# A change to a kernel

A Trainium2 kernel in raw Bass. Each change is traced through the code before it is run; then its result is given, and at the end why.

## The inputs

From the reference program:

~~~python
D_MODEL = 1024
BATCH = 1
SEQ = 256
DEPTH = 2
CHUNK = 64
Q_BLOCK = 128
RMS_EPS = 1e-6
LN_EPS = 1e-5
ROPE_THETA = 500000.0
ROPE_FRACTION = 4
DIFF_HEADS = D_MODEL // 256
DIFF_HEAD_DIM = 64
DIFF_WIDTH = DIFF_HEADS * 2 * DIFF_HEAD_DIM
CONV_CHANNELS = D_MODEL - DIFF_WIDTH
CONV_WIDTH = 31
SSM_CHANNELS = D_MODEL // 4
SSM_GROUP = 16
SSM_GROUPS = SSM_CHANNELS // SSM_GROUP
SSM_STATE = 64
DT_MIN = 1e-3
DT_MAX = 1e-1
MLA_V_DIM = 128
MLA_HEADS = (D_MODEL - SSM_CHANNELS) // MLA_V_DIM
MLA_NOPE_DIM = 128
MLA_ROPE_DIM = 64
MLA_Q_RANK = D_MODEL // 4
MLA_KV_RANK = D_MODEL // 8
MLA_ROPE_THETA = 10000.0
D_FF = -(-8 * D_MODEL // (3 * 256)) * 256
EVEN_IN = 3 * DIFF_WIDTH + 2 * CONV_CHANNELS
ODD_IN = SSM_CHANNELS + MLA_Q_RANK + MLA_KV_RANK + MLA_ROPE_DIM
GRID_W = 64
CTX_LEN = 256
HEAD_DIM = 64
NA_HEADS = 8
NA_WIN_H = 8
NA_WIN_W = 16
GQA_Q_HEADS = 8
GQA_KV_HEADS = 2
GQA_REP = GQA_Q_HEADS // GQA_KV_HEADS
NA_WIDTH = NA_HEADS * HEAD_DIM
EPS = 1e-6
def setup_inputs(seed=0):
    out = dict(first_inputs(seed))
    for name, value in second_inputs(seed + 1).items():
        if name != "x":
            out[name + "_2"] = value
    return out
def setup_inputs(seed=0):
    import zlib
    import numpy as np
    out = dict(_drawn_inputs(seed))
    spreads = {}
    factors = {'l0_mix_post': 2.814,
     'l0_subln': 3.302,
     'l0_conv_ln_g': 3.852,
     'l0_conv_ln_b': 3.678,
     'l0_ffn_pre': 3.1,
     'l0_ffn_post': 4.4,
     'l1_mix_pre': 4.204,
     'l1_mix_post': 5.059,
     'l1_a_re': 8.0,
     'l1_a_im': 2.829,
     'l1_log_dt': 3.027,
     'l1_b_re': 4.218,
     'l1_b_im': 3.778,
     'l1_c_re': 3.853,
     'l1_c_im': 4.103,
     'l1_b_glu': 8.0,
     'l1_q_norm': 8.0,
     'l1_kv_norm': 5.542,
     'l1_ffn_pre': 4.02,
     'l1_ffn_post': 6.093,
     'b_mod_2': 5.56,
     'norm1_2': 8.0,
     'na_rpb_2': 8.0,
     'q_gain_2': 8.0,
     'k_gain_2': 8.0,
     'norm2_2': 5.361,
     'final_norm_2': 2.82}
    for name, (base, spread) in spreads.items():
        noise = np.random.default_rng([zlib.crc32(name.encode()), seed]).standard_normal(out[name].shape)
        drawn = base * np.exp(spread * noise) if base else spread * noise
        out[name] = __import__('jax').numpy.asarray(drawn.astype(out[name].dtype))
    for name, factor in factors.items():
        out[name] = (out[name] * factor).astype(out[name].dtype)
    return out
~~~

## The kernel

This version passes the check below. Parts that the changes do not touch are left out, as marked.

~~~python
from contextlib import ExitStack
import numpy as np
import concourse.bass as bass
from concourse import mybir
F32 = mybir.dt.float32
F32R = mybir.dt.float32r
I32 = mybir.dt.int32
ALU = mybir.AluOpType
ACT = mybir.ActivationFunctionType
AX_X = mybir.AxisListType.X
P = 128
D = 1024
SEQ = 256
TT = SEQ // P
KD = D // P
FF = -(-8 * D // (3 * 256)) * 256
HALF = 1024
RING = 6
# ... lines 19 to 21 left out
DN_CH = GU_W // P
# ... lines 23 to 29 left out
RPB_R, RPB_C = 15, 31
CTX, XS = 0, 1
# ... lines 32 to 41 left out
    at, out = 0, {}
# ... lines 43 to 76 left out
def lay_out(x):
# ... lines 78 to 102 left out
    return {
        "vecs": np.ascontiguousarray(np.concatenate([v[n] for n, _ in VEC], 1)),
        "rows": np.concatenate([np.asarray(r[n], f).reshape(1, -1) for n, _ in ROW], 1),
# ... lines 106 to 114 left out
    }
WEIGHTS = ["l0_w_in", "l0_w_out", "l0_w_gate", "l0_w_up", "l0_w_down", "l1_w_in", "l1_w_glu", "l1_w_uq", "l1_w_ukv",
           "l1_w_out", "l1_w_gate", "l1_w_up", "l1_w_down", "w_mod_2", "w_in_2", "w_pa_2", "w_pb_2", "w_o_2",
           "w_ffn_in_2", "w_ffn_out_2"]
class Plan:
# ... lines 120 to 128 stand in the diff
            col = at[n] if at else col
            step = min(rows, {512: 2, 256: 4, 192: 4, 384: 2}[width])
            parts = []
            for k in range(0, rows, step):
                self.source[self.count] = (w, k, step, col, width)
                parts.append((self.count, k, step))
                self.count += 1
# ... lines 136 to 144 stand in the diff
        self.source[name] = (gate, up, down)
        self.count += FF_CH
    def modulation(self, name, l, w, n):
        self.order.append(name)
        self.first[name] = self.count
# ... lines 150 to 156 left out
    def split(self, end):
        return end - sum(j < end for j in self.whole)
    def end(self, name):
        at = self.order.index(name) + 1
        return self.first[self.order[at]] if at < len(self.order) else self.count
def build(nc, a, out):
    plan = Plan()
    w_in2, w_mod = a["w_in_2"], a["w_mod_2"]
    plan.gemm("in0", a["l0_w_in"], [512] * 5)
    for name, n in (("mod0_scores", 4), ("mod0_rows", 4), ("mod0_values", 4), ("mod0_conv", 30)):
        plan.modulation(name, 0, w_mod[0], n)
    plan.gemm("out0", a["l0_w_out"], [512] * 2)
# ... lines 169 to 171 left out
    plan.gemm("in1", a["l1_w_in"], [512, 192])
    plan.modulation("mod1_lat", 1, w_mod[1], 3)
    plan.gemm("uq", a["l1_w_uq"], [384] * 3)
    plan.gemm("ukv", a["l1_w_ukv"], [512] * 3)
# ... lines 176 to 180 left out
    plan.gemm("out1", a["l1_w_out"], [512] * 2)
    plan.modulation("mod1_norm", 1, w_mod[1], 7)
    assert plan.mod_taken == [48, 48]
    plan.ffn("ffn1", a["l1_w_gate"], a["l1_w_up"], a["l1_w_down"])
# ... lines 185 to 193 stand in the diff
        f_in = a["w_ffn_in_2"][l]
        plan.ffn(f"ffn_{n}", f_in[:, 0:FF], f_in[:, FF:2 * FF], a["w_ffn_out_2"][l])
    FFNS = [n for n in plan.order if n.startswith("ffn")]
    split_at, n_split = {}, 0
    for n, pairs in (("mix0", 4), ("out0", 4), ("ffn0", 4), ("mix1", 4), ("lat1", 2), ("out1", 1), ("ffn1", 4),
                     ("mix_c0", 4), ("m_c0", 4), ("ffn_c0", 4), ("mix_x0", 4), ("m_x0", 4), ("ffn_x0", 4),
                     ("mix_c1", 4), ("mix_x1", 4), ("m_x1", 4), ("ffn_x1", 4)):
        split_at[n] = n_split
        n_split += pairs
    NORMS = ["mix0", "ffn0", "mix1", "ffn1", "mix_c0", "ffn_c0", "mix_x0", "ffn_x0", "mix_c1", "mix_x1", "ffn_x1"]
    norm_no = {n: i for i, n in enumerate(NORMS)}
    RES = ["out0", "ffn0", "out1", "ffn1", "o_c0", "ffn_c0", "o_x0", "ffn_x0", "o_x1", "ffn_x1"]
# ... lines 206 to 211 stand in the diff
        unit_at[n] = n_units
        n_units += u
    head_at = {n: u // 2 for n, u in unit_at.items()}
    y_at = {"mla": 0, "c0": MH, "x0": MH + 8, "x1": MH + 16}
    qt_at = {"c0": 0, "x0": 7, "c1": 14, "x1": 17}
    with ExitStack() as stack:
        def sb(name, shape, dt=F32, st=stack):
            return st.enter_context(nc.sbuf_tensor(name, shape, dt))
        def sem(name):
            return stack.enter_context(nc.semaphore(name))
# ... lines 222 to 224 left out
        X = sb("X", [P, TT, D])
        Y = sb("Y", [P, TT, D])
        xh = sb("xh", [P, KD, SEQ], F32R)
        xl = sb("xl", [P, KD, SEQ], F32R)
# ... lines 229 to 242 left out
        C = extra[:, :].rearrange("p (t d) -> p t d", t=TT)
        used = {}
        def view(phase, *shape, at=None):
            n = int(np.prod(shape))
            at = used.get(phase, 0) if at is None else at
# ... lines 248 to 257 left out
        qk = Y
# ... lines 259 to 285 left out
        uT1 = Y[:, :, MH * MN:]
        pT1 = view("l1", 2, 2, SEQ, at=proj_at)
        k1 = Y[:, :, 0:MH * MN]
# ... lines 289 to 293 left out
        wglu = Y[:, 0, 0:512].rearrange("p (k n) -> p k n", k=2)
        gates = view("b2", TT, 2 * D)
# ... lines 296 to 301 left out
        kT, vv = [None, None], [None, None]
        gkT, gv = [None, None], [None, None]
        for s in (CTX, XS):
            kT[s], vv[s] = view("b2", 4, SEQ), view("b2", TT, 512)
# ... lines 306 to 311 stand in the diff
        sg2, h2 = view("b2", TT, GU_W, at=pT_at), view("b2", TT, GU_W, at=pT_at + TT * GU_W)
        bank = [stack.enter_context(nc.psum_tensor(f"bank{i}", [P, 512], F32)) for i in range(8)]
        scratch, modbank = bank[6], bank[7]
        accb = [[bank[0], bank[1]], [bank[2], bank[3]]]
        gub = [bank[4], bank[5]]
        def C_(name):
            return con[:, CCOL[name][0]:CCOL[name][1]]
        def V_(name, k=None):
            s, e = VCOL[name]
            return vec[:, s:e] if k is None else vec[:, s + k:s + k + 1]
# ... lines 322 to 337 left out
        sumsq, std, rstd, sumsq4, spare = scalars(TT), scalars(TT), scalars(TT), scalars(4), scalars(1)
# ... lines 339 to 354 left out
        norm_ss, norm_std, norm_xn = sem("norm_ss"), sem("norm_std"), sem("norm_xn")
        norm_tr, norm_xt, xt_split = sem("norm_tr"), sem("norm_xt"), sem("xt_split")
        evac = sem("evac")
        y_half, res_ss, res_sum, res_std, res_done = (sem(n) for n in ("y_half", "res_ss", "res_sum", "res_std", "res_done"))
        silu_ready, h_ready, hid_tr, hid_split = sem("silu_ready"), sem("h_ready"), sem("hid_tr"), sem("hid_split")
        dve_step, act_step = sem("dve_step"), sem("act_step")
# ... lines 361 to 372 left out
        at_sc, at_max, at_exp, at_p, at_tr, at_ev, at_pv, at_y = (
            sem(n) for n in ("at_sc", "at_max", "at_exp", "at_p", "at_tr", "at_ev", "at_pv", "at_y"))
        scale_set, bias_set, g_sq, g_std, qkv_ready, qt_tr, qt_ev = (
            sem(n) for n in ("scale_set", "bias_set", "g_sq", "g_std", "qkv_ready", "qt_tr", "qt_ev"))
# ... lines 377 to 387 stand in the diff
        @block.sync
        def _(sp):
            sp.dma_start(X[:, 0, :], a["x"][0:P, :]).then_inc(x_in, 16)
            sp.dma_start(X[:, 1, :], a["x"][P:SEQ, :]).then_inc(x_in, 16)
# ... lines 392 to 398 left out
            def load(j):
                w, k, rows, col, width = plan.source[j]
                slot_free(j)
                dst = raw[:, j % RING, 0:rows * width].rearrange("p (k n) -> p k n", k=rows)
                src = w[k * P:(k + rows) * P, col:col + width].rearrange("(k p) n -> p k n", p=P)
                if rows > 1:
                    h = rows // 2
                    parts = [(dst[:, 0:h], src[:, 0:h]), (dst[:, h:], src[:, h:])]
                else:
                    h = width // 2
                    parts = [(dst[:, :, 0:h], src[:, :, 0:h]), (dst[:, :, h:], src[:, :, h:])]
                for d, s in parts:
                    sp.dma_start(d, s).then_inc(raw_loaded[j % RING], 16)
            def load_gu(slot, gate, up, c, col):
                dst = raw[:, slot, :].rearrange("p (k n) -> p k n", k=2)
                for w, at in ((gate, 0), (up, GU_W)):
                    sp.dma_start(dst[:, :, at:at + GU_W],
# ... lines 416 to 443 left out
            def load_bias(l):
                sp.wait_ge(xt_split, split_at["m_c0" if l == 0 else "m_x0"] + 4)
                for h in range(NAH):
                    for half, dr in ((0, 5), (1, 4)):
                        at = (l * NAH + h) * RPB_R * RPB_C + dr * RPB_C + RPB_C // 2 - 63
                        src = bass.AP(a["rpb"].tensor, at, [[1, 64], [RPB_C, 6], [1, 64]])
                        sp.dma_start(bias[64 * half:64 * half + 64, h, :, :], src).then_inc(bias_in, 16)
# ... lines 451 to 453 left out
            for name in plan.order:
                if name == "in1":
                    sp.wait_ge(res_done, TT)
# ... lines 457 to 460 left out
                if name.startswith("ffn"):
                    load_ffn(name, load_ctx if name == "ffn1" else None)
                else:
                    for j in range(plan.first[name], plan.end(name)):
                        load(j)
                        if j == 2:
                            sp.dma_start(row[:, :], a["rows"].broadcast_to([P, NR])).then_inc(row_in, 16)
# ... lines 468 to 470 left out
            sp.wait_ge(xt_split, n_split)
            sp.dma_start(fgain, a["post"][4:5, :].broadcast_to([P, D])).then_inc(fgain_in, 16)
            for t in range(TT):
                sp.wait_ge(fin, t + 1)
                sp.dma_start(out[t * P:(t + 1) * P, :], Y[:, t, :]).then_inc(out_stored, 16)
# ... lines 476 to 498 left out
        def _(act):
            at = [0]
            def hi_until(end):
                for j in range(at[0], min(end, plan.count)):
                    if j in plan.whole:
                        continue
                    s = j % RING
                    n = size(j) if j in plan.source else HALF
                    act.wait_ge(raw_loaded[s], 32 * (j // RING + 1))
                    if j >= RING:
                        act.wait_ge(chunk_used, j - RING + 1)
                    nc.scalar.activation(wh[:, s, 0:n], raw[:, s, 0:n], ACT.Copy).then_inc(hi_ready, 1)
                at[0] = max(at[0], end)
# ... lines 512 to 523 left out
            def row_norm(name, src, scale, shift, ready, meanwhile=lambda: None):
                n = norm_no[name]
                prepare_roots()
                for t in range(TT):
                    ready(t)
                    if TT * n + t:
                        act.wait_ge(norm_ss, TT * n + t)
                    nc.scalar.activation(xf.rearrange("p a b -> p (a b)"), src[:, t, :], ACT.Square,
                                         accum_out=sumsq[:, t:t + 1]).then_inc(norm_ss, 1)
                    act.wait_ge(norm_ss, TT * n + t + 1)
                    nc.scalar.activation(std[:, t:t + 1], sumsq[:, t:t + 1], ACT.Sqrt, scale=1.0 / D, bias=eps6)\
                      .then_inc(norm_std, 1)
                meanwhile()
                banks = turn_banks(name)
                for pair in range(KD // 2):
                    act.wait_ge(norm_tr, 4 * n + pair + 1)
                    if pair >= 2:
                        act.wait_ge(xt_split, split_at[name] + pair - 1)
                    for k in (2 * pair, 2 * pair + 1):
                        c = 256 * (k % 2)
                        nc.scalar.activation(xf[:, pair % 2, c:c + 256], banks[pair][:, c:c + 256], ACT.Identity,
                                             scale=scale(k), bias=shift(k)).then_inc(norm_xt, 1)
# ... lines 546 to 572 left out
            def post_ffn(name, next_gain):
                hi_until(plan.end(name) + RING - 2)
                prepare_roots()
                act.wait_ge(chunk_used, plan.end(name))
                for n in range(2):
                    post_squares(name, n, accb[n])
                post_roots(name, next_gain)
            def residual_done(name, t):
                act.wait_ge(res_done, TT * res_no[name] + t + 1)
# ... lines 582 to 611 left out
            row_norm("mix0", X, lambda k: V_("l0_mix_pre", k), lambda k: zero, lambda t: act.wait_ge(x_in, 16 * TT),
# ... lines 613 to 622 left out
            act.wait_ge(evac, plan.tile_no["in0"] + 5)
# ... lines 624 to 639 left out
            for qb in range(2):
# ... lines 641 to 643 left out
                for i in range(2 * DHEADS):
                    b = (bank[4 + i // per], bank[i // per])[qb]
# ... lines 646 to 650 left out
            nc.scalar.activation(w0T, bank[4][:, :].rearrange("p (a b) -> p a b", a=DHEADS), ACT.Copy).then_inc(wt_ev, 1)
            act.wait_ge(wt_tr, 2)
            for b in range(2):
                nc.scalar.activation(w1T[:, 4 * b:4 * b + 4, :], bank[b][:, :].rearrange("p (a b) -> p a b", a=4),
# ... lines 655 to 668 left out
            row_norm("ffn0", X, lambda k: V_("l0_ffn_pre", k), lambda k: zero, lambda t: residual_done("out0", t),
                     lambda: hi_until(plan.first["ffn0"] + 2))
            ffn("ffn0", sg1)
            post_ffn("ffn0", 2)
            row_norm("mix1", X, lambda k: V_("l1_mix_pre", k), lambda k: zero, lambda t: residual_done("ffn0", t),
                     lambda: hi_until(plan.first["in1"] + 2))
            tail("in1")
            act.wait_ge(evac, plan.tile_no["in1"] + 2)
# ... lines 677 to 680 left out
            for k in range(3):
                nc.scalar.activation(xf[:, k // 2, 256 * (k % 2):256 * (k % 2) + 256],
                                     bank[k // 2][:, 256 * (k % 2):256 * (k % 2) + 256], ACT.Identity,
# ... lines 684 to 687 left out
            for b in range(8):
                act.wait_ge(mla_tr, b + 1)
                two = bank[b % 6][:, :].rearrange("p (a b) -> p a b", a=2)
# ... lines 691 to 696 left out
                else:
                    nc.scalar.activation(qrT[:, 2, :], bank[1][:, 0:256], ACT.Copy).then_inc(mla_ev, 1)
                    ins = nc.scalar.activation(krT, bank[1][:, 256:512], ACT.Copy)
                ins.then_inc(mla_ev, 1)
            act.dma_start(wglu, a["l1_w_glu"].rearrange("(k p) n -> p k n", p=P)).then_inc(glu_in, 16)
            def softmax(name, n_units, keys, p_ring, p_slots, pT, kcs):
                u0 = unit_at[name]
                def exps(u):
# ... lines 705 to 708 left out
                    nc.scalar.activation(p_ring[:, u % p_slots, 0:keys(u)], bank[u % 3][:, 0:keys(u)], ACT.Exp,
# ... lines 710 to 712 left out
                for u in range(n_units):
# ... lines 714 to 720 left out
                    nc.scalar.activation(pT[:, h % 2, 0:n, (u % 2) * P:(u % 2) * P + P],
                                         bank[3 + u % 2][:, 0:n * P].rearrange("p (a b) -> p a b", a=n), ACT.Copy)\
# ... lines 723 to 729 left out
            for c in range(SSM_T):
                nc.scalar.activation(yv[:, 256 * c:256 * c + 256], scratch[:, 256 * c:256 * c + 256], ACT.Sigmoid,
                                     bias=V_("b_glu", c)).then_inc(z_sig, 1)
            post_gemm("out1", 3)
# ... lines 734 to 740 stand in the diff
                act.wait_ge(scale_set, norm_no[name] - 3)
                row_norm(name, (C, X)[s], lambda k: nscale[:, k:k + 1], lambda k: mod_col(l, shift, k, s), ready)
            def evac_qk(name, s):
                for b, dst in enumerate(qk_banks(name, s)):
                    q = qt_at[name] + b
                    act.wait_ge(qt_tr, q + 1)
                    nc.scalar.activation(dst, bank[b % 6][:, :].rearrange("p (a b) -> p a b", a=2), ACT.Copy)\
                      .then_inc(qt_ev, 1)
            def evac_in(name, s):
                n = ("c0", "x0", "c1", "x1").index(name)
                act.wait_ge(g_sq, n + 1)
                nc.scalar.activation(gsd, gsq, ACT.Sqrt, scale=1.0 / HD, bias=eps6).then_inc(g_std, 1)
# ... lines 753 to 758 stand in the diff
                    evac_qk(name, s)
                    hi_until(plan.end("in_c1") + RING)
                    return
                hi_until(plan.tiles[f"in_{name}"][5][2][0][0] + RING - 2)
                evac_in(name, s)
                ahead_tile = plan.end(f"in_{name}") + RING - 2
                hi_until(ahead_tile)
                n = ("c0", "x0", "x1").index(name)
                act.wait_ge(evac, plan.tile_no[f"in_{name}"] + 9)
                for t in range(TT):
                    nc.scalar.activation(gates[:, t, :], gates[:, t, :], ACT.Sigmoid).then_inc(gate_sig, 1)
                evac_qk(name, s)
                hi_until(plan.end(f"in_{name}") + RING)
                keys = SEQ if s == CTX else 2 * SEQ
                softmax(name, 2 * (NAH + GQH), lambda u: keys, p2, 2, pT2, lambda u: keys // P)
                tail(f"pb_{name}")
                for pair in range(4):
                    act.wait_ge(m_tr, 4 * n + pair + 1)
                    if pair >= 2:
                        act.wait_ge(xt_split, split_at[f"m_{name}"] + pair - 1)
                    nc.scalar.activation(xf[:, pair % 2, :], turn_banks(f"m_{name}")[pair][:, :], ACT.Copy).then_inc(m_ev, 1)
                tail(f"o_{name}")
                mod_norm(f"ffn_{name}", s, l, 3, lambda t: residual_done(f"o_{name}", t))
                ffn(f"ffn_{name}", sg2)
                tail(f"ffn_{name}")
            half_block(CTX, 0, lambda t: act.wait_ge(ctx_in, 16))
            half_block(XS, 0, lambda t: residual_done("ffn1", t))
            half_block(CTX, 1, lambda t: residual_done("ffn_c0", t))
            half_block(XS, 1, lambda t: residual_done("ffn_x0", t))
# ... lines 788 to 796 left out
        def _(dve):
# ... lines 798 to 803 left out
                dve.wait_ge(dve_step, steps[0] - back)
            def split(k, n, src, done):
                h = xh[:, k:k + n, :]
                shaped = src.rearrange("p (a b) -> p a b", a=n)
# ... lines 808 to 823 stand in the diff
                tile_done(name, i)
                width = plan.tiles[name][i][1]
                for t, b in enumerate(pair_of(name, i)):
                    ins = put(t, b[:, 0:width])
                    ins.then_inc(evac, 1) if t == TT - 1 else step(ins)
            def post_products(name, n, banks):
                r = 4 * res_no[name] + 2 * n
                for i, t in enumerate((1, 0)):
                    if t == 0:
                        dve.wait_ge(res_ss, r + 1)
                    v.tensor_tensor(Y[:, t, 512 * n:512 * n + 512], banks[t][:, :], gain[:, 512 * n:512 * n + 512], ALU.mult)\
                     .then_inc(y_half, 1)
            def post_add(name):
                r = res_no[name]
                for t in range(TT):
                    dve.wait_ge(res_ss, 4 * r + 3 + t)
                    v.tensor_tensor(sumsq[:, t:t + 1], sumsq4[:, t:t + 1], sumsq4[:, 2 + t:3 + t], ALU.add).then_inc(res_sum, 1)
                dve.wait_ge(y_half, 4 * r + 4)
                for t in range(TT):
                    dve.wait_ge(res_std, TT * r + t + 1)
                    step(v.reciprocal(rstd[:, t:t + 1], std[:, t:t + 1]))
                    settle()
                    v.scalar_tensor_tensor(out=X[:, t, :], in0=Y[:, t, :], scalar=rstd[:, t:t + 1], in1=X[:, t, :],
                                           op0=ALU.mult, op1=ALU.add).then_inc(res_done, 1)
            def post_gemm(name):
                dve.wait_ge(gain_in, 16 * (res_no[name] + 1))
                for n in range(2):
                    tile_done(name, n)
                    post_products(name, n, pair_of(name, n))
# ... lines 853 to 855 left out
            def post_ffn(name):
                dve.wait_ge(gain_in, 16 * (res_no[name] + 1))
                dve.wait_ge(chunk_used, plan.end(name))
                for n in range(2):
                    post_products(name, n, accb[n])
                post_add(name)
            def ffn(name, sg, h):
                f = FFNS.index(name)
                def hidden(i):
# ... lines 865 to 868 left out
                    src = scratch[:, :].rearrange("p (a b) -> p a b", a=DN_CH)
                    v.tensor_copy(hh[:, :, :], src).then_inc(hid_split, 1)
                    dve.wait_ge(hid_split, i * 2 + (2 * f * FF_STEPS + 1))
                    v.tensor_tensor(hl[:, :, :], src, words(hh)[:, :, :], ALU.subtract).then_inc(hid_split, 1)
# ... lines 873 to 887 left out
            row_norm("mix0", X)
            dve.wait_ge(row_in, 16)
            for i, (q, k) in enumerate((("lq1", "lk1"), ("lq2", "lk2"))):
                v.tensor_tensor_reduce(R_(q), R_(q), R_(k), 1.0, 0.0, ALU.mult, ALU.add, lamp[:, i:i + 1]).then_inc(lam_p, 1)
# ... lines 892 to 901 left out
            for part in (6.28125, 0.0019350051879882812, float(2 * np.pi - 6.28125 - 0.0019350051879882812)):
                settle()
                step(v.scalar_tensor_tensor(out=th, in0=kf, scalar=-part, in1=th, op0=ALU.mult, op1=ALU.add))
# ... lines 905 to 909 left out
            step(v.tensor_scalar(lam, lam, -0.2, None, ALU.add))
# ... lines 911 to 915 left out
            step(v.tensor_scalar(cs, cs, -2.0, 1.0, ALU.mult, ALU.add))
            step(v.tensor_tensor(den, den, t8b, ALU.add))
# ... lines 918 to 924 left out
            step(v.tensor_scalar(cs, cs, -1.0, None, ALU.add))
# ... lines 926 to 945 left out
            v.tensor_tensor(bbar[1], bbar[1], ptmp[1], ALU.add).then_inc(b_bar, 1)
# ... lines 947 to 967 left out
            dve.wait_ge(evac, plan.tile_no["in0"] + 2)
# ... lines 969 to 991 left out
            dve.wait_ge(evac, plan.tile_no["in0"] + 5)
# ... lines 993 to 1020 left out
            for qb in range(2):
# ... lines 1022 to 1029 left out
                v.tensor_reduce(osq[:, 4 * qb:4 * qb + 4], sq, AX_X, ALU.add).then_inc(o_sq, 1)
# ... lines 1031 to 1065 left out
            for pair in range(2):
                dve.wait_ge(conv_z, 2 * pair + 2)
                split(4 + 2 * pair, 2, yc[:, 2 * pair:2 * pair + 2, :].rearrange("p a b -> p (a b)"), xt_split)
            def modulation(l):
                rows = xf[0:24, 1, :]
                dve.wait_ge(chunk_used, plan.mod_end[l])
                dve.wait_ge(xt_split, split_at[f"ffn{l}"] + 4)
                v.tensor_copy(rows, modbank[0:24, :]).then_inc(mod_row, 1)
                dve.wait_ge(mod_tr, l + 1)
                bm = V_("b_mod").rearrange("p (l c n) -> p l c n", l=2, c=4)[:, l]
                for c in range(4):
                    src = modbank[:, 24 * c:24 * c + 24].rearrange("p (n s) -> p n s", s=2)
                    v.tensor_tensor(mod[:, l, c], src, spread(bm[:, c].unsqueeze(2), 12, 2), ALU.add).then_inc(mod_ready, 1)
# ... lines 1079 to 1087 left out
            dve.wait_ge(evac, plan.tile_no["in1"] + 2)
# ... lines 1089 to 1103 left out
            split(0, 2, xf[:, 0, :], xt_split)
            dve.wait_ge(lat_ev, 3)
            split(2, 1, xf[:, 1, 0:256], xt_split)
            dve.wait_ge(xt_split, split_at["lat1"] + 2)
# ... lines 1108 to 1110 left out
            dve.wait_ge(evac, plan.tile_no["uq"] + 3)
# ... lines 1112 to 1128 left out
            dve.wait_ge(evac, plan.tile_no["ukv"] + 3)
            settle()
            v.engine_nop().then_inc(mla_rope, 1)
            def softmax(name, n_units, keys, p_ring, p_slots, per_chunk, first_chunk):
                u0 = unit_at[name]
                def top(u):
                    g = u0 + u
                    dve.wait_ge(at_sc, g + 1)
                    v.tensor_reduce(nmax[:, g % 4:g % 4 + 1], bank[u % 3][:, 0:keys(u)], AX_X, ALU.max, negate=True)\
                     .then_inc(at_max, 1)
                def output(c):
                    dve.wait_ge(at_pv, head_at[name] + per_chunk * (c + 1))
                    split(first_chunk + c, 1, bank[5 + c % 2][:, 0:SEQ], at_y)
# ... lines 1142 to 1158 left out
            for j in range(SSM_J):
                dve.wait_ge(bu_done, j + 1)
                b = bank[j % 3]
# ... lines 1162 to 1170 left out
                step(v.tensor_tensor(rot[:, 0, 0:SEQ], rot[:, 0, 0:SEQ], rot[:, 1, 0:SEQ], ALU.add))
# ... lines 1172 to 1174 left out
                for i in range(2):
                    step(v.tensor_tensor_scan(rot[:, 1, SEQ * i:SEQ * i + SEQ], decay, rot[:, 0, SEQ * i:SEQ * i + SEQ], 0.0,
                                              ALU.mult, ALU.add))
# ... lines 1178 to 1190 left out
            for c in range(SSM_T):
                ins = v.scalar_tensor_tensor(out=zz[:, 0, 256 * c:256 * c + 256], in0=uT1[:, c, :], scalar=V_("d_skip", c),
                                             in1=scratch[:, 256 * c:256 * c + 256], op0=ALU.mult, op1=ALU.add)
                ins.then_inc(y_skip, 1) if c == SSM_T - 1 else step(ins)
            dve.wait_ge(z_sig, SSM_T)
            step(v.tensor_tensor(zz[:, 0, :], zz[:, 0, :], zz[:, 1, :], ALU.mult))
            settle()
            split(0, 2, zz[:, 0, :], xt_split)
            post_gemm("out1")
# ... lines 1200 to 1206 stand in the diff
                return x.rearrange("p (a b) -> p a b", a=2)
            def scaled_norm(name, s, l, which):
                g = V_(f"norm{1 if which == 1 else 2}_{l}")
                v.scalar_tensor_tensor(out=as24(nscale), in0=mod_cols(l, which, s), scalar=1.0, in1=as24(g),
                                       op0=ALU.add, op1=ALU.mult).then_inc(scale_set, 1)
                row_norm(name, (C, X)[s])
# ... lines 1213 to 1217 left out
            def gate_spread(name, dst):
                dve.wait_ge(gate_mm, gate_no[name] + 1)
                for i, b in enumerate((scratch, modbank)):
                    v.tensor_copy(dst[:, 512 * i:512 * i + 512], b[:, :]).then_inc(gate_set, 1)
            def gated_gemm(name, dst):
                dve.wait_ge(gate_set, 2 * gate_no[name] + 2)
                for n in range(2):
                    tile_done(name, n)
                    half = slice(512 * n, 512 * n + 512)
                    for t, b in enumerate(pair_of(name, n)):
                        step(v.tensor_tensor(Y[:, t, half], b[:, :], gain[:, half], ALU.mult))
                        settle()
                        ins = v.tensor_tensor(dst[:, t, half], dst[:, t, half], Y[:, t, half], ALU.add)
                        ins.then_inc(res_done, 1) if n == 1 else step(ins)
                    v.engine_nop().then_inc(evac, 1)
            def gated_ffn(name, dst):
                dve.wait_ge(gate_set, 2 * gate_no[name] + 2)
                dve.wait_ge(chunk_used, plan.end(name))
                for t in range(TT):
                    for n in range(2):
                        half = slice(512 * n, 512 * n + 512)
                        step(v.tensor_tensor(Y[:, t, half], accb[n][t][:, :], gain2[:, half], ALU.mult))
                    settle()
                    v.tensor_tensor(dst[:, t, :], dst[:, t, :], Y[:, t, :], ALU.add).then_inc(res_done, 1)
            def head_norm(name, s, l, first):
                n = ("c0", "x0", "c1", "x1").index(name)
# ... lines 1244 to 1248 left out
                for t in range(TT):
                    step(v.tensor_tensor(sq, xs_[t], xs_[t], ALU.mult))
                    settle()
                    ins = v.tensor_reduce(gsq[:, cols[t]], sq, AX_X, ALU.add)
# ... lines 1253 to 1258 left out
                for t in range(TT):
# ... lines 1260 to 1269 left out
                    if s == XS:
# ... lines 1271 to 1273 left out
                        rotate(pairs[:, :, :, 0], pairs[:, :, :, 1], c, sn_, ta, tb, step)
                        settle()
                    for g in range(GKV):
                        step(v.tensor_copy(kdup[:, t, P * g:P * g + P].rearrange("p (two d) -> p two d", two=2),
# ... lines 1278 to 1287 stand in the diff
                    def put(t, p):
                        if what == 0:
                            return v.tensor_scalar(Y[:, t, 0:512], p, float(HD) ** -0.5, None, ALU.mult)
                        if what == 1:
                            return v.tensor_copy(Y[:, t, 512:], p)
# ... lines 1293 to 1299 left out
                        return v.tensor_copy(gates[:, t, 512 * (what - 5):512 * (what - 4)], p)
                    take(job, i, put)
                    if what == 4:
                        dve.wait_ge(evac, plan.tile_no[job] + i + 1)
                        settle()
                        next(norm)
# ... lines 1306 to 1312 stand in the diff
                    rows = bias.rearrange("p h d u -> p (h d) u")
                    v.tensor_tensor(rows, rows, spread(C_("colmask").unsqueeze(1), NAH * 6, 64), ALU.add).then_inc(bias_set, 1)
                dve.wait_ge(evac, plan.tile_no[job] + 9)
                keys = SEQ if s == CTX else 2 * SEQ
# ... lines 1317 to 1321 left out
                for branch, b in enumerate(("pa", "pb")):
                    for i in range(2):
                        to = (m2, Y)[branch]
                        take(f"{b}_{name}", i,
                             lambda t, p: v.tensor_tensor(to[:, t, 512 * i:512 * i + 512], p,
                                                          gates[:, t, D * branch + 512 * i:D * branch + 512 * i + 512], ALU.mult))
                dve.wait_ge(evac, plan.tile_no[f"pb_{name}"] + 2)
                settle()
                for t in range(TT):
                    v.tensor_tensor(m2[:, t, :], m2[:, t, :], Y[:, t, :], ALU.add).then_inc(m_ready, 1)
                gate_spread(f"o_{name}", gain)
                gate_diagonal(f"ffn_{name}", s, l, 5)
                for pair in range(4):
                    dve.wait_ge(m_ev, 4 * n + pair + 1)
                    split(2 * pair, 2, xf[:, pair % 2, :], xt_split)
                dst = (C, X)[s]
                gate_spread(f"ffn_{name}", gain2)
                gated_gemm(f"o_{name}", dst)
# ... lines 1340 to 1351 stand in the diff
            settle()
            for t in range(TT):
                v.scalar_tensor_tensor(out=Y[:, t, :], in0=X[:, t, :], scalar=rstd[:, t:t + 1], in1=fgain, op0=ALU.mult,
                                       op1=ALU.mult).then_inc(fin, 1)
        @block.tensor
        def _(pe):
# ... lines 1358 to 1361 left out
            def product(dst, x_hi, x_lo, w_hi, w_lo, first, last):
                mm(dst, x_hi, w_hi, start=first, stop=False, skip_group_check=True)
                mm(dst, x_lo, w_hi, start=False, stop=False, skip_group_check=True)
                return mm(dst, x_hi, w_lo, start=False, stop=last, skip_group_check=True)
            def x_ready(name, pairs=4):
                pe.wait_ge(xt_split, split_at[name] + pairs)
            def column_tile(name, i, shift=0, x_name=None):
                q = plan.tile_no[name] + i
                if q >= 3:
                    pe.wait_ge(evac, q - 2)
                _, width, parts = plan.tiles[name][i]
# ... lines 1373 to 1379 stand in the diff
                        first, last = k == 0, j == parts[-1][0] and r == rows - 1
# ... lines 1381 to 1391 stand in the diff
                    w, k0, rows, col, width = plan.source[j]
                    n = col // width
                    c = slice(22 - 2 * n, 22 - 2 * n + P)
                    pe.wait_ge(raw_loaded[j % RING], 32 * (j // RING + 1))
                    for r in range(rows):
                        k = k0 + r
                        ins = mm(modbank[:, :], cw[:, k, c], raw[:, j % RING, r * width:(r + 1) * width],
# ... lines 1399 to 1405 left out
            def turn(b, src, done):
                for i in range(2):
                    for t in range(TT):
                        ins = tr(b[:, 256 * i + P * t:256 * i + P * t + P], src(i, t), ident)
                ins.then_inc(done, 1)
# ... lines 1411 to 1418 stand in the diff
                    more = 0 if i is None else i * RING
                    if f + step:
                        pe.wait_ge(h_ready, (0 if i is None else i * TT) + TT * (f * FF_STEPS + step))
                    for c in range(GU_CH):
                        pe.wait_ge(hi_ready, more + plan.split(j + c + 1))
                        pe.wait_ge(lo_ready, more + plan.split(j + c + 1))
                        if x_name:
                            x_ready(x_name, c + 1)
                        s = (j + c) % RING
                        for r in range(2):
                            k = 2 * c + r
                            w = slice(r * 512, r * 512 + 512)
                            for t in range(TT):
                                x = slice(t * P, t * P + P)
                                ins = product(gub[t][:, :], xh[:, k, x], xl[:, k, x], wh[:, s, w], wl[:, s, w],
                                              k == 0, k == KD - 1)
                        ins.then_inc(chunk_used, 1)
                def hidden_turn(i=None, step=0):
                    pe.wait_ge(h_ready, (0 if i is None else i * TT) + TT * (f * FF_STEPS + step + 1))
                    if f + step:
                        pe.wait_ge(hid_split, (0 if i is None else i * 2) + 2 * (f * FF_STEPS + step))
                    turn(scratch, lambda c, t: h[:, t, c * P:c * P + P], hid_tr)
                def down(j, i=None, step=0, first=False, last=False):
                    more = 0 if i is None else i * RING
                    pe.wait_ge(hid_split, (0 if i is None else i * 2) + 2 * (f * FF_STEPS + step + 1))
                    for c in range(DN_CH):
# ... lines 1445 to 1447 left out
                        for n in range(2):
                            w = slice(n * 512, n * 512 + 512)
                            for t in range(TT):
                                x = slice(t * P, t * P + P)
                                ins = product(accb[n][t][:, :], hh[:, c, x], hl[:, c, x], wh[:, s, w], wl[:, s, w],
                                              first and c == 0, last and c == DN_CH - 1)
                        ins.then_inc(chunk_used, 1)
                gate_up(j0, x_name=name)
# ... lines 1456 to 1466 left out
            def softmax(name, n_units, scores, p_ring, p_slots, pT, kcs, weighted, per_chunk):
# ... lines 1468 to 1470 left out
                def score(u):
                    if u >= 3:
                        pe.wait_ge(at_exp, u0 + u - 2)
                    scores(u, bank[u % 3]).then_inc(at_sc, 1)
                def value(h):
# ... lines 1476 to 1479 left out
                    weighted(h, bank[5 + c % 2], pT[:, h % 2]).then_inc(at_pv, 1)
                score(0)
                score(1)
                for u in range(n_units):
# ... lines 1484 to 1488 left out
                    for kc in range(kcs(u)):
                        ins = tr(bank[3 + u % 2][:, kc * P:kc * P + P], p_ring[:, u % p_slots, kc * P:kc * P + P], ident)
# ... lines 1491 to 1496 left out
            gemm("in0", x_name="mix0")
            pe.wait_ge(evac, plan.tile_no["in0"] + 5)
            pe.wait_ge(rope_done, TT)
            for b in range(4):
                turn(bank[b], lambda i, t: qk[:, t, (2 * b + i) * P:(2 * b + i + 1) * P], qk_tr)
            pe.wait_ge(glu_done, 1)
            for b in range(2):
                if b:
                    pe.wait_ge(u_ev, b)
                turn(scratch, lambda i, t: u0[:, t, (2 * b + i) * P:(2 * b + i + 1) * P], u_tr)
            pe.wait_ge(b_bar, 2)
            pe.wait_ge(u_ev, 2)
            for b in range(4):
                if b:
                    pe.wait_ge(b_ev, 2 * b)
                turn(scratch, lambda i, t: bbar[i][:, 2 * b + t, :], b_tr)
            pe.wait_ge(qk_ev, 4)
            for qb in range(2):
                n, per = ((P, 4), (SEQ, 2))[qb]
                for i in range(2 * DHEADS):
                    h, c = i % DHEADS, slice(64 * (i // DHEADS), 64 * (i // DHEADS) + 64)
                    b = bank[(4 if qb == 0 else 0) + i // per][:, (i % per) * n:(i % per) * n + n]
# ... lines 1519 to 1561 left out
            pe.wait_ge(evac, plan.tile_no["in1"] + 2)
# ... lines 1563 to 1575 left out
            for b in range(8):
                if b >= 6:
                    pe.wait_ge(mla_ev, b - 5)
                def src(i, t):
# ... lines 1580 to 1647 left out
            def half_block(s, l):
# ... lines 1649 to 1651 left out
                pe.wait_ge(evac, plan.tile_no[f"in_{name}"] + len(plan.tiles[f"in_{name}"]))
                pe.wait_ge(qkv_ready, ("c0", "x0", "c1", "x1").index(name) + 1)
                banks = [("k", 0), ("k", 1), ("gk", 0)] if name == "c1" else \
                    [("q", 0), ("q", 1), ("k", 0), ("k", 1), ("gq", 0), ("gq", 1), ("gk", 0)]
                for b, (what, half) in enumerate(banks):
                    if b == 6:
                        pe.wait_ge(qt_ev, qt_at[name] + 1)
                    def src(i, t):
# ... lines 1660 to 1707 left out
                pe.wait_ge(gate_set, 2 * gate_no[f"ffn_{name}"] + 2)
# ... lines 1709 to 1724 left out
~~~

## The check

Each version is built for the chip and then run in the instruction-level simulator with its race detector on. The run must end, and the outputs must be finite and agree with the reference within bounds. A version can fail by a data race, a semaphore race, a deadlock, NaN or inf, wrong values, a read of memory that it has not written, or a refusal by the build. The simulator fills memory that was never written with NaN and refuses most reads of bytes that still belong to an earlier tile.

## Change 1, to the kernel above

~~~diff
--- before.py
+++ after.py
@@ -120,9 +120,14 @@
     def __init__(self):
         self.count, self.tiles, self.order, self.first, self.source = 0, {}, [], {}, {}
         self.tile_no, self.evacuated = {}, 0
+        self.first_pair, self.pair_no = {}, 0
         self.whole, self.mod_taken, self.mod_end = [], [0, 0], [0, 0]
-    def gemm(self, name, w, widths, counted=True, at=None):
+    def gemm(self, name, w, widths, at=None, pair=None):
         self.order.append(name)
+        if pair is not None:
+            self.pair_no += (pair - self.pair_no) % 3
+        self.first_pair[name] = self.pair_no
+        self.pair_no += len(widths)
         self.first[name] = self.count
         tiles, col, rows = [], 0, w.shape[0] // P
         for n, width in enumerate(widths):
@@ -136,9 +141,8 @@
             tiles.append((col, width, parts))
             col += width
         self.tiles[name] = tiles
-        if counted:
-            self.tile_no[name] = self.evacuated
-            self.evacuated += len(tiles)
+        self.tile_no[name] = self.evacuated
+        self.evacuated += len(tiles)
     def ffn(self, name, gate, up, down):
         self.order.append(name)
         self.first[name] = self.count
@@ -185,9 +189,9 @@
     for s, l in ((CTX, 0), (XS, 0), (CTX, 1), (XS, 1)):
         n = f"{'cx'[s]}{l}"
         if n == "c1":
-            plan.gemm("in_c1", w_in2[l], [512, 512, 256], at=[512, 1024, 2048])
+            plan.gemm("in_c1", w_in2[l], [512, 512, 256], at=[512, 1024, 2048], pair=2)
             continue
-        plan.gemm(f"in_{n}", w_in2[l], [512] * 4 + [256] + [512] * 4)
+        plan.gemm(f"in_{n}", w_in2[l], [512] * 4 + [256] + [512] * 4, pair=None if n == "x1" else 2)
         plan.gemm(f"pa_{n}", a["w_pa_2"][l], [512] * 2)
         plan.gemm(f"pb_{n}", a["w_pb_2"][l], [512] * 2)
         plan.gemm(f"o_{n}", a["w_o_2"][l], [512] * 2)
@@ -206,6 +210,7 @@
     res_no = {n: i for i, n in enumerate(RES)}
     GATED = RES[4:]
     gate_no = {n: i for i, n in enumerate(GATED)}
+    AHEAD = {"mix_c0": "ffn1", "mix_x0": "ffn_c0", "mix_c1": "ffn_x0"}
     ATTN = {"mla": 2 * MH, "c0": 2 * (NAH + GQH), "x0": 2 * (NAH + GQH), "x1": 2 * (NAH + GQH)}
     unit_at, n_units = {}, 0
     for n, u in ATTN.items():
@@ -306,6 +311,7 @@
             gkT[s], gv[s] = view("b2", GKV, SEQ), view("b2", TT, P)
         kdup = xf[:, :, 0:2 * P]
         m2 = view("b2", TT, D, at=bias_at)
+        early = gates[:, 0, :].rearrange("p (t d) -> p t d", t=TT)
         gain2 = gates[:, 1, 0:D]
         diag = p2
         gst = view("b2", TT, (GQH + GKV) * HD, at=pT_at)
@@ -377,11 +383,13 @@
         gate_sig, m_ready, m_tr, m_ev, diag_set, gate_mm, gate_set, fin_ss, fin_std, fin = (
             sem(n) for n in ("gate_sig", "m_ready", "m_tr", "m_ev", "diag_set", "gate_mm", "gate_set", "fin_ss", "fin_std", "fin"))
         def pair_of(name, i):
-            p = 2 * ((plan.tile_no[name] + i) % 3)
+            p = 2 * ((plan.first_pair[name] + i) % 3)
             return bank[p], bank[p + 1]
         def turn_banks(name):
             if name.startswith("ffn"):
                 return bank[0:4]
+            if name in AHEAD:
+                return bank[4:8]
             job = name.replace("mix_", "in_").replace("mix", "in").replace("m_", "o_")
             return [b for b in bank[0:6] if b not in pair_of(job, 0)]
         block = stack.enter_context(nc.Block())
@@ -734,7 +742,7 @@
             row_norm("ffn1", X, lambda k: V_("l1_ffn_pre", k), lambda k: zero, lambda t: residual_done("out1", t),
                      lambda: hi_until(plan.first["ffn1"] + 2))
             ffn("ffn1", sg1)
-            post_ffn("ffn1", None)
+            hi_until(plan.end("ffn1") + RING - 2)
             def mod_col(l, which, k, s):
                 return mod[:, l, k % 4, 2 * which + k // 4, s:s + 1]
             def mod_norm(name, s, l, shift, ready):
@@ -753,6 +761,9 @@
             def half_block(s, l, ready):
                 name = f"{'cx'[s]}{l}"
                 mod_norm(f"mix_{name}", s, l, 0, ready)
+                if name == "c0":
+                    act.wait_ge(xt_split, split_at["mix_c0"] + 4)
+                    post_ffn("ffn1", None)
                 if name == "c1":
                     tail("in_c1")
                     evac_in(name, s)
@@ -808,16 +819,22 @@
                 step(v.tensor_copy(h, shaped))
                 settle()
                 v.tensor_tensor(xl[:, k:k + n, :], shaped, words(h), ALU.subtract).then_inc(done, 1)
-            def row_norm(name, src):
+            def norm_rows(name, src):
                 n = norm_no[name]
+                dst = early if name in AHEAD else Y
                 for t in range(TT):
                     dve.wait_ge(norm_std, TT * n + t + 1)
                     step(v.reciprocal(rstd[:, t:t + 1], std[:, t:t + 1]))
                     settle()
-                    v.tensor_scalar(Y[:, t, :], src[:, t, :], rstd[:, t:t + 1], None, ALU.mult).then_inc(norm_xn, 1)
+                    v.tensor_scalar(dst[:, t, :], src[:, t, :], rstd[:, t:t + 1], None, ALU.mult).then_inc(norm_xn, 1)
+            def norm_splits(name):
+                n = norm_no[name]
                 for pair in range(KD // 2):
                     dve.wait_ge(norm_xt, KD * n + 2 * pair + 2)
                     split(2 * pair, 2, xf[:, pair % 2, :], xt_split)
+            def row_norm(name, src):
+                norm_rows(name, src)
+                norm_splits(name)
             def tile_done(name, i):
                 dve.wait_ge(chunk_used, plan.tiles[name][i][2][-1][0] + 1)
             def take(name, i, put):
@@ -1200,7 +1217,6 @@
             row_norm("ffn1", X)
             modulation(1)
             ffn("ffn1", sg1, h1)
-            post_ffn("ffn1")
             def mod_cols(l, which, s):
                 return mod[:, l, :, 2 * which:2 * which + 2, s].rearrange("p b a -> p a b")
             def as24(x):
@@ -1278,10 +1294,13 @@
                                            spread(x[:, nq + g:nq + g + 1, :], 2, HD)))
                 settle()
                 v.engine_nop().then_inc(qkv_ready, 1)
-            def half_block(s, l):
+            def half_block(s, l, last_addition=lambda: None):
                 name = f"{'cx'[s]}{l}"
                 job = f"in_{name}"
                 scaled_norm(f"mix_{name}", s, l, 1)
+                if f"mix_{name}" in AHEAD:
+                    last_addition()
+                    dve.wait_ge(res_done, TT * (res_no[AHEAD[f"mix_{name}"]] + 1))
                 tiles = [1, 2, 4] if name == "c1" else range(9)
                 norm = head_norm(name, s, l, GQH if name == "c1" else 0)
                 for i, what in enumerate(tiles):
@@ -1306,7 +1325,7 @@
                     if what == (4 if name == "c1" else 6):
                         next(norm, None)
                 if name == "c1":
-                    return
+                    return None
                 n = ("c0", "x0", "x1").index(name)
                 if s == XS:
                     dve.wait_ge(bias_in, 16 * 2 * NAH * (l + 1))
@@ -1340,12 +1359,11 @@
                 dve.wait_ge(res_done, TT * (res_no[f"o_{name}"] + 1))
                 scaled_norm(f"ffn_{name}", s, l, 4)
                 ffn(f"ffn_{name}", sg2, h2)
-                gated_ffn(f"ffn_{name}", dst)
-                dve.wait_ge(res_done, TT * (res_no[f"ffn_{name}"] + 1))
-            half_block(CTX, 0)
-            half_block(XS, 0)
-            half_block(CTX, 1)
-            half_block(XS, 1)
+                return lambda: gated_ffn(f"ffn_{name}", dst)
+            add = half_block(CTX, 0, lambda: post_ffn("ffn1"))
+            add = half_block(XS, 0, add)
+            half_block(CTX, 1, add)
+            half_block(XS, 1)()
             dve.wait_ge(fin_std, 1)
             step(v.reciprocal(rstd, std))
             dve.wait_ge(fgain_in, 16)
@@ -1373,7 +1391,7 @@
                 for j, k0, rows in parts:
                     chunk_ready(j)
                     if x_name:
-                        x_ready(x_name, (k0 + rows) // 2)
+                        x_ready(x_name, max((k0 + rows) // 2, 2 if x_name in AHEAD else 1))
                     s = j % RING
                     for r in range(rows):
                         k = k0 + r
@@ -1381,11 +1399,13 @@
                         w = slice(r * width, (r + 1) * width)
                         for t in range(TT):
                             x = slice(t * P, t * P + P)
-                            ins = product(bank[2 * (q % 3) + t][:, 0:width], xh[:, shift + k, x], xl[:, shift + k, x],
+                            ins = product(pair_of(name, i)[t][:, 0:width], xh[:, shift + k, x], xl[:, shift + k, x],
                                           wh[:, s, w], wl[:, s, w], first, last)
                     ins.then_inc(chunk_used, 1)
             def gemm(name, shift=0, x_name=None):
                 for i in range(len(plan.tiles[name])):
+                    if i == 1 and x_name in AHEAD:
+                        pe.wait_ge(res_done, TT * (res_no[AHEAD[x_name]] + 1))
                     column_tile(name, i, shift, x_name if i == 0 else None)
             def modulate(name):
                 for j in range(plan.first[name], plan.end(name)):
@@ -1411,8 +1431,9 @@
             def rows_turn(name):
                 n = norm_no[name]
                 pe.wait_ge(norm_xn, TT * n + TT)
+                rows = early if name in AHEAD else Y
                 for pair in range(KD // 2):
-                    turn(turn_banks(name)[pair], lambda i, t: Y[:, t, (2 * pair + i) * P:(2 * pair + i + 1) * P], norm_tr)
+                    turn(turn_banks(name)[pair], lambda i, t: rows[:, t, (2 * pair + i) * P:(2 * pair + i + 1) * P], norm_tr)
             def ffn(name, h, between=lambda: None):
                 f, j0 = FFNS.index(name), plan.first[name]
                 def gate_up(j, i=None, step=0, x_name=None):
~~~

### Trace

1. Hunks in order.
   - Plan gains `first_pair`/`pair_no`; `counted` goes and every gemm gets a `tile_no`.
   - `in_c0`, `in_x0` and `in_c1` ask for pair 2.
   - `AHEAD` maps mix_c0, mix_x0 and mix_c1 to ffn1, ffn_c0 and ffn_x0.
   - `early` is a view of `gates[:, 0, :]`.
   - `pair_of` uses `first_pair`; `turn_banks` gives AHEAD norms banks 4 to 7.
   - ACT: `post_ffn("ffn1")` moves behind mix_c0's norm, after a wait on `xt_split`.
   - DVE: `row_norm` is cut in two with destination `early`; the closing additions become lambdas run inside the next block, followed by a `res_done` wait.
   - PE: `x_ready` has a floor, `column_tile` uses `pair_of`, tile 1 waits on `res_done`, and `rows_turn` reads `early`.

2. Pair numbers. The printed gemms before `in_c0` are in0 5, out0 2, in1 2, uq 3, ukv 3, out1 2, which make 17, and 17 % 3 = 2. Lines 169 to 171 and 176 to 180 are left out, but `pair=2` forces the residue anyway. Each full block takes 9+2+2+2 = 15 tiles, so x0 and c1 also start at 2. c1 takes 3, so x1 starts at pair 2. No visible call passes `counted`.

3. Does `evac >= q - 2` still protect a pair? Inside a block `first_pair` and `tile_no` advance together, so tile 3 of `in_c0` (pair 2) waits for tile 0's evacuation. Tiles 1 and 2 (banks 0 to 3) were held by `accb`, and are covered in step 5. The rotation through pa (2,0), pb (1,2) and o (0,1) is continuous.

4. Banks of the ahead norm. PE turns write banks 4, 5, 6, 7 for pairs 0 to 3. Banks 4 and 5 are `gub`; the last `hidden_turn` waited `h_ready`, so their contents had been consumed. Bank 6 is `scratch`; `down` waited `hid_split`, whose second increment follows the last read. Bank 7 is `modbank`; for c0 its DVE reads in `modulation(1)` precede `norm_xn`, on which `rows_turn` waits. For later blocks PE waits `gate_set, 2 * gate_no[...] + 2` after `gate_spread` read it. All four are free.

5. Tile 0 goes into banks 4 and 5, which hold turned pairs 0 and 1. Its first chunk has k0 + rows = 2, giving 1, raised to 2 by `max(..., 2 if x_name in AHEAD else 1)`. `xt_split` at base+2 follows DVE's `norm_xt >= KD*n + 4`, so ACT has read both banks. Chunks 2 to 4 ask for 2, 3, 4. Tile 1 (banks 0, 1) waits `res_done` at TT*(res_no+1), after the last addition, which follows every read of `accb`: DVE's products, and ACT's squares through `res_ss` and `res_std`. Tile 2 comes later in PE order. Tile 0's own writes touch neither bank that DVE and ACT read at that time.

6. Can the wait loop close? For c0: ACT converts through end(ffn1)+4, which is exactly tile 0's four chunks. Its last, j = end+3, needs `chunk_used` end-2, which ffn1 supplies. ACT then runs mix_c0's norm: `scale_set >= 1` comes from DVE, turns from PE, splits from DVE. ACT then waits `xt_split` +4 and enters `post_ffn`. DVE reaches `post_ffn` after its splits, with no dependence on tile 0. `res_done` releases tile 1. For x0 and c1 the addition needs only DVE, `chunk_used` and `gate_set`, so ACT's conversions waiting on tile 1 do not feed back. The old `post_ffn` also converted the same four chunks first.

7. Is each residual finished before use? mix_c0 reads C, guarded by `ctx_in`. mix_x0 reads X after ffn1, added in block c0. mix_c1 reads C after ffn_c0, added in block x0. mix_x1 reads X after ffn_x0, added in block c1. ACT's `ready` waits name exactly those, and DVE waits `res_done` after each addition. Lambdas bind their own frame's `name` and `dst`. x1's lambda is called at once; the removed closing wait on `res_done` is replaced, before the final X read, by `fin_std`, whose producer is unprinted but whose position after x1's residual is unchanged in the diff.

8. `early`. `gates` is [P, 2, 2048]; row 0 splits into two rows of 1024. `gain2` is `gates[:, 1, 0:D]`, so the pending addition's multiplier is untouched. Previous readers of gates, the pa and pb products, are DVE instructions long done. The next writer of row 0 is tile 5's put, after `chunk_used` beyond the turns; `gain2` is overwritten by tiles 5 and 6 of t = 1, after the addition. In c0, `h1` and `sg1` are already consumed when DVE passes the last `hid_tr`. Does `hh` or `gain` alias gates row 0? Their definitions are left out; the printed lines show no such overlap.

9. Small buffers. xf: ACT's Square in mix_x0 follows `scale_set >= 3`, which DVE issues after the ffn splits; in c0, `modulation(1)`'s use of xf ended with `mod_tr`. `post_squares` comes after `xt_split` +4, so its scratch space, if it is xf, is free. `std`, `sumsq` and `rstd`: the norm's root was consumed before `norm_xn`, and the added `xt_split` wait puts ACT's new roots behind that. kdup in xf is written after the `res_done` wait.

10. Y. The additions write Y while PE turns read `early`, so the old conflict with norm rows in Y is avoided. Tile 0's put into Y comes after DVE waits `res_done`. For mix_x1 rows go to Y as before; its turns into banks 0 to 3 follow ACT's `evac_qk` of c1 through `norm_std` and `norm_xn`.

11. The floor of 1 for other norms only asks for a split that is produced anyway. Semaphore incrementers are unchanged: `res_done`, `xt_split` and `norm_xn` from DVE, `chunk_used` from PE, all monotone.

12. No fault is found. The riskiest new access is tile 0's matmul into bank 5 while the norm's second pair leaves it; `x_ready(x_name, max((k0 + rows) // 2, 2 ...))` closes it, and the `res_done` wait at i == 1 closes banks 0 to 3. The remaining doubt is unseen aliasing of `gates[:, 0]`. The forecast is a pass.

Verdict before the run: it passes the check (chance of passing: 84 in 100).

### Result

The version passed the check.

## Why change 1 passed

A near version failed with a data race:

~~~text
RaceCondition: Single-core race (core 0)
WRITE(Y) without proper synchronization with prior op READ(Y) which is DVE instruction #755, but this WRITE is only synchronized with DVE instructions through #754.
Prior Instruction I-5543 : DVE TensorScalarPtr wait:S[dve_step]>=481 out=[dt.float32@X_set+1024:[[2048, 128], [1, 1024]]] in=[dt.float32@Y_set+1024:[[2048, 128], [1, 1024]], dt.float32@small_set+8:[[400, 128], [1, 1]], dt.float32@X_set+1024:[[2048, 128], [1, 1024]]] op0=AluOpType.mult reverse0=False op1=AluOpType.add reverse1=False apply_transpose=False is_tensor_scalar_addr=False is_scalar_tensor_tensor=True is_tensor_tensor_scan=False negate_second_output=False  update:S[res_done]++1
[cut]
~~~

From that version to this one:

~~~diff
--- before.py
+++ after.py
@@ -1299,5 +1299,7 @@
                 job = f"in_{name}"
                 scaled_norm(f"mix_{name}", s, l, 1)
-                last_addition()
+                if f"mix_{name}" in AHEAD:
+                    last_addition()
+                    dve.wait_ge(res_done, TT * (res_no[AHEAD[f"mix_{name}"]] + 1))
                 tiles = [1, 2, 4] if name == "c1" else range(9)
                 norm = head_norm(name, s, l, GQH if name == "c1" else 0)
@@ -1362,5 +1364,4 @@
             add = half_block(XS, 0, add)
             half_block(CTX, 1, add)
-            dve.wait_ge(res_done, TT * (res_no["ffn_x0"] + 1))
             half_block(XS, 1)()
             dve.wait_ge(fin_std, 1)
~~~

The easiest place to break is `Y` between the deferred addition and the next projection. In block c0, DVE runs `post_add("ffn1")`, whose last instruction reads `Y[:, 1, :]`. Soon afterwards tile 0's `put` writes `Y[:, t, 0:512]`. That tile's matmuls need no `res_done`, since PE waits for it only at `i == 1`, so `chunk_used` orders nothing here.

The line that holds is `dve.wait_ge(res_done, TT * (res_no[AHEAD[f"mix_{name}"]] + 1))`. For ffn1 this is 2 × (3 + 1) = 8, the increment made by the t = 1 addition itself.

The near version called `last_addition()` without that wait. Its message names I-5543, which reads `Y_set+1024`, writes `X_set+1024` and increments `res_done`: the t = 1 addition. The later WRITE(Y) was ordered only through DVE #754, not #755. The message does not print the writer; tile 0's put for t = 1 is likely.

The deciding rule, that DVE's program order alone does not synchronize this write to `Y` with DVE's earlier read of it, comes from the message. The Trainium skill's vector-engine page reports stale reads after writes, not this direction.

In the kernel before the change, `row_norm` wrote `Y` only after `norm_std`, which for mix_c0 lies behind ACT's wait on `scale_set`, raised by DVE after the ffn1 addition; `half_block` also closed with a `res_done` wait.

On a chip. No chip run of this version is shown, and a pass in the simulator leaves that open.

The trace in hindsight. The forecast was right. Step 10 decided it: "Tile 0's put into Y comes after DVE waits `res_done`", the wait the near version lacked. Step 12 ranked bank 5 as the riskiest access, but the near version's message shows the `Y` ordering as the neighbouring failure.

One sentence of step 10 is false, without effect on the verdict: the additions do not write `Y` while PE turns read `early`. `last_addition()` runs after `norm_splits`, whose last `norm_xt` wait follows all of that norm's turns. 

Step 8 left open whether `hh` or `gain` alias `gates[:, 0]`, and step 7 relied on an unprinted producer of `fin_std`; both rest on left-out lines. The pass settles them for the simulator only. Step 9 was conditional on whether the squares' scratch space is `xf`.

To carry over. When an addition is deferred into the next block on the same engine, check that a wait that covers its completion, or an explicit drain, stands before the next write to the buffer it reads, even where the next producer's semaphore seems to follow.
